# A change to a kernel

A Trainium2 kernel in Tile. Each change is traced through the code before it is run; then its result is given, and at the end why.

## The inputs

From the reference program:

~~~python
D_MODEL = 1024
BATCH = 1
SEQ = 256
DEPTH = 2
DEC_BATCH = 1
DEC_SEQ = 512
PAST_LEN = 128
HEAD_DIM = 64
N_HEADS = D_MODEL // HEAD_DIM
N_HEADS_NA = N_HEADS // 4
N_HEADS_DIL = N_HEADS - N_HEADS_NA
D_NA = N_HEADS_NA * HEAD_DIM
D_DIL = N_HEADS_DIL * HEAD_DIM
GRID_W = 64
NA_ROWS = 8
NA_COLS = 16
NA_Q_COLS = 16
NA_K_COLS = NA_Q_COLS + NA_COLS
DIL_PATTERNS = ((128, 1), (512, 4), (2048, 16))
DIL_BLOCK = 64
N_EXPERTS = 16
EXPERT_FF = D_MODEL
CAPACITY_FACTOR = 2
RMS_EPS = 1e-6
kernel_name = 'hybrid_na_dilated_ec_encoder'
_drawn_inputs = setup_inputs
def setup_inputs(seed: int = 0) -> dict:
    key = jax.random.key(seed)
    ks = jax.random.split(key, 14)
    f32 = jnp.float32
    nrm = jax.random.normal
    return {
        'x_prompt': nrm(ks[0], (BATCH, SEQ, D_MODEL), f32),
        'x_sample': nrm(ks[1], (DEC_BATCH, DEC_SEQ, D_MODEL), f32),
        'norm1': 1.0 + 0.01 * nrm(ks[2], (DEPTH, D_MODEL), f32),
        'w_in': nrm(ks[3], (DEPTH, D_MODEL, 3 * D_MODEL), f32) * D_MODEL ** -0.5,
        'rpb': 0.1 * nrm(ks[4], (DEPTH, N_HEADS_NA, 2 * NA_ROWS - 1, 2 * NA_COLS - 1), f32),
        'gain_na': 1.0 + 0.01 * nrm(ks[5], (DEPTH, D_NA), f32),
        'gain_dil': 1.0 + 0.01 * nrm(ks[6], (DEPTH, D_DIL), f32),
        'w_out': nrm(ks[7], (DEPTH, D_MODEL, D_MODEL), f32) * D_MODEL ** -0.5,
        'norm2': 1.0 + 0.01 * nrm(ks[8], (DEPTH, D_MODEL), f32),
        'w_router': nrm(ks[9], (DEPTH, D_MODEL, N_EXPERTS), f32) * D_MODEL ** -0.5,
        'w_gate': nrm(ks[10], (DEPTH, N_EXPERTS, D_MODEL, EXPERT_FF), f32) * D_MODEL ** -0.5,
        'w_up': nrm(ks[11], (DEPTH, N_EXPERTS, D_MODEL, EXPERT_FF), f32) * D_MODEL ** -0.5,
        'w_down': nrm(ks[12], (DEPTH, N_EXPERTS, EXPERT_FF, D_MODEL), f32) * EXPERT_FF ** -0.5,
        'final_norm': 1.0 + 0.01 * nrm(ks[13], (D_MODEL,), f32),
    }
def setup_inputs(seed=0):
    import zlib
    import numpy as np
    out = dict(_drawn_inputs(seed))
    spreads = {}
    factors = {'norm1': 2.983, 'gain_na': 6.731, 'gain_dil': 5.375, 'norm2': 5.581, 'final_norm': 5.495}
    for name, (base, spread) in spreads.items():
        noise = np.random.default_rng([zlib.crc32(name.encode()), seed]).standard_normal(out[name].shape)
        drawn = base * np.exp(spread * noise) if base else spread * noise
        out[name] = __import__('jax').numpy.asarray(drawn.astype(out[name].dtype))
    for name, factor in factors.items():
        out[name] = (out[name] * factor).astype(out[name].dtype)
    return out
~~~

## The kernel

This version passes the check below.

~~~python
from contextlib import ExitStack
from itertools import chain
import numpy as np
import concourse.bass as bass
import concourse.tile as tile
from concourse import mybir
F32 = mybir.dt.float32
F32R = mybir.dt.float32r
U32 = mybir.dt.uint32
AF = mybir.ActivationFunctionType
OP = mybir.AluOpType
AX = mybir.AxisListType
D = 1024
KT = D // 128
DEPTH = 2
HEADS = 16
DH = 64
NA_HEADS = 4
EXPERTS = 16
FF = 1024
EPS = 1e-6
SP, SS = 256, 512
NTOK = SS + SP
CAP_S, CAP_P = 2 * SS // EXPERTS, 2 * SP // EXPERTS
CAP = CAP_S + CAP_P
TW = 2 * SS - 128
BIG = -1.0e30
PAD = 14
UNITS = [("v", 0), ("qk", 0), ("qk", 1), ("qk", 2), ("v", 1), ("qk", 3), ("qk", 4), ("v", 2),
         ("qk", 5), ("qk", 6), ("v", 3), ("qk", 7)]
TILES = NTOK // 128
TRUNKS = ((0, SS), (SS, NTOK))
class Stream:
    def __init__(self, nc):
        self.nc = nc
        self.load, self.chunks, self.parts = [], [], {}
        self.loaded = self.split = 0
    def add(self, pool, src, parts, size, hilo, ahead):
        first = len(self.chunks)
        self.chunks += [(len(self.load), i) for i in range(parts)]
        self.load.append([pool, src, parts, size, hilo, ahead, None])
        return first
    def prefetch(self, n):
        while self.loaded < min(n, len(self.load)):
            e = self.load[self.loaded]
            e[6] = e[0]().tile([128, e[2] * e[3]], F32, name="raw")
            self.dma = self.nc.sync.dma_start(e[6], e[1])
            self.loaded += 1
    def convert(self, n):
        nc = self.nc
        while self.split < min(n, len(self.chunks)):
            g, i = self.chunks[self.split]
            self.prefetch(g + 1)
            _, _, parts, size, hilo, ahead, raw = self.load[g]
            w = raw[:, i * size:(i + 1) * size]
            hi, lo = (p.tile([128, size], F32R, name=n) for p, n in zip(hilo, ("hi", "lo")))
            nc.scalar.activation(hi, w, AF.Copy)
            nc.vector.tensor_sub(lo, w, hi.bitcast(F32))
            self.parts[self.split] = (hi, lo)
            self.split += 1
            if i == parts - 1:
                self.prefetch(g + 1 + ahead)
    def get(self, i, ahead):
        self.convert(i + 1 + ahead)
        return self.parts.pop(i)
def drain(*gens):
    for g in gens:
        for _ in g:
            pass
class Clock:
    now = 0.0
def conduct(main, sides, clock):
    due = [0.0] * len(sides)
    done = set()
    def step(i):
        d = next(sides[i], -1)
        if d == -1:
            done.add(i)
        return d
    for c in main:
        clock.now += c
        for i in range(len(sides)):
            due[i] = min(due[i] + c, 0.5)
            while due[i] > 0 and i not in done:
                d = step(i)
                if d is None or d == -1:
                    break
                due[i] -= d
    while len(done) < len(sides):
        clock.now += 0.2
        for i in range(len(sides)):
            if i not in done:
                step(i)
class Kernel:
    def __init__(self, ctx, tc, a):
        self.tc, self.nc, self.a = tc, tc.nc, a
        nc = self.nc
        self.const = ctx.enter_context(tc.tile_pool(name="const", bufs=1))
        self.dram = ctx.enter_context(tc.tile_pool(name="dram", bufs=1, space=bass.MemoryType.DRAM))
        ctx.enter_context(tc.manual_schedule())
        self.ident = self.const.tile([128, 128], F32, name="ident")
        nc.scalar.dma_start(self.ident, a["ident"])
        self.half = self.const.tile([128, 16], F32, name="half")
        nc.gpsimd.memset(self.half, -0.5)
        self.gcol = self.const.tile([128, DEPTH, KT], F32, name="gcol")
        nc.gpsimd.dma_start(self.gcol, a["gains"])
        self.wr = self.const.tile([128, DEPTH, KT, EXPERTS], F32, name="wr")
        nc.gpsimd.dma_start(self.wr, a["w_router"])
        self.xres = self.dram.tile([NTOK, D], F32, name="xres")
        self.table = self.dram.tile([NTOK, D], F32, name="table")
        self.ws = Stream(nc)
    def psum(self, tag, shape=(128, 512)):
        return self.pp.tile(list(shape), F32, name=tag, bufs=1 if tag in ("av", "o") else 2)
    def pool(self, st, name, bufs=1, side="left"):
        return st.enter_context(self.tc.tile_pool(name=name, bufs=bufs, reuse_waits="tile", side=side))
    def x_rows(self, l, t):
        return (self.a["x"] if l == 0 else self.xres)[t * 128:(t + 1) * 128]
    def rstd(self, pool, ss, n, scale):
        nc = self.nc
        v = pool.tile([128, n], F32, name="var", bufs=4)
        nc.vector.tensor_scalar(v, ss, scale, EPS, op0=OP.mult, op1=OP.add)
        r = pool.tile([128, n], F32, name="rstd", bufs=4)
        nc.gpsimd.tensor_tensor(r, v, self.half[:, :n], op=OP.pow)
        return r
    def bcast(self, pool, row, name):
        t = pool.tile([128, D], F32, name=name)
        self.nc.gpsimd.dma_start(t, bass.AP(tensor=row.tensor, offset=row.offset, ap=[[0, 128], [1, D]]))
        return t
    def norm_tile(self, pool, x, g, out):
        nc = self.nc
        ss = pool.tile([128, 1], F32, name="ss", bufs=4)
        nc.scalar.activation(out, x, AF.Square, accum_out=ss)
        r = self.rstd(pool, ss, 1, 1.0 / D)
        nc.vector.scalar_tensor_tensor(out, x, r, g, op0=OP.mult, op1=OP.mult)
    def norm1(self, l, pool, hT):
        nc = self.nc
        g = self.bcast(pool, self.a["norm1"][l:l + 1], "g1")
        xs, hs, rs = {}, {}, {}
        def load(t):
            if t < TILES:
                xs[t] = pool.tile([128, D], F32, name="x", bufs=4)
                nc.scalar.dma_start(xs[t], self.x_rows(l, t))
        def statistics(t):
            if t < TILES:
                hs[t] = pool.tile([128, D], F32, name="xn", bufs=3)
                ss = pool.tile([128, 1], F32, name="ss", bufs=4)
                nc.scalar.activation(hs[t], xs[t], AF.Square, accum_out=ss)
                rs[t] = self.rstd(pool, ss, 1, 1.0 / D)
        for t in range(4):
            load(t)
        statistics(0)
        statistics(1)
        for t in range(TILES):
            h, s = hs[t], slice(t * 128, (t + 1) * 128)
            nc.vector.scalar_tensor_tensor(h, xs[t], rs[t], g, op0=OP.mult, op1=OP.mult)
            load(t + 4)
            for b in range(2):
                p = self.psum("tp")
                for k in range(4):
                    c = (4 * b + k) * 128
                    nc.tensor.transpose(p[:, k * 128:(k + 1) * 128], h[:, c:c + 128], self.ident)
                p = p.rearrange("p (k c) -> p k c", k=4)
                ks = slice(4 * b, 4 * b + 4)
                nc.scalar.activation(hT[0][:, ks, s], p, AF.Copy)
                nc.vector.tensor_sub(hT[1][:, ks, s], p, hT[0][:, ks, s].bitcast(F32))
            statistics(t + 2)
            yield
    def x_stationary(self, p, hT, s, ws):
        nc = self.nc
        for k, (hi, lo) in enumerate(ws):
            nc.tensor.matmul(p, hT[0][:, k, s], hi, start=k == 0, stop=False)
            nc.tensor.matmul(p, hT[0][:, k, s], lo, start=False, stop=False)
            nc.tensor.matmul(p, hT[1][:, k, s], hi, start=False, stop=k == KT - 1)
            yield k
    def project(self, first, pool, hT, qk, vs, norms):
        nc = self.nc
        for n, (kind, i) in enumerate(UNITS):
            self.units = n
            c = first + 2 * n
            if kind == "qk":
                out = [pool.tile([128, NTOK], F32R, name=f"qk{j}", bufs=2) for j in range(4)]
                for a in range(2):
                    hi, lo = (w.rearrange("p (k c) -> p k c", k=KT) for w in self.ws.get(c + a, 2))
                    h, r = out[2 * a], out[2 * a + 1]
                    f = DH ** -0.5 if a == 0 else 1.0
                    for t0, t1 in TRUNKS:
                        s = slice(t0, t1)
                        p = self.psum("pj")[:, :t1 - t0]
                        for k in range(KT):
                            nc.tensor.matmul(p, hi[:, k, :], hT[0][:, k, s], start=k == 0, stop=False)
                            nc.tensor.matmul(p, hi[:, k, :], hT[1][:, k, s], start=False, stop=False)
                            nc.tensor.matmul(p, lo[:, k, :], hT[0][:, k, s], start=False, stop=k == KT - 1)
                            self.units += (t1 - t0) / NTOK / 16
                            if k < KT - 1:
                                yield (t1 - t0) / 800
                        nc.scalar.activation(h[:, s], p, AF.Copy, scale=f)
                        nc.vector.scalar_tensor_tensor(r[:, s], p, f, h[:, s].bitcast(F32),
                                                       op0=OP.mult, op1=OP.subtract)
                        if a == 1 and t1 == NTOK:
                            qk[i] = out
                        yield (t1 - t0) / 800
            else:
                ws = []
                for a in range(2):
                    hi, lo = (w.rearrange("p (k c) -> p k c", c=256) for w in self.ws.get(c + a, 1))
                    ws += [(hi[:, k, :], lo[:, k, :]) for k in range(KT // 2)]
                v = pool.tile([128, TILES, 4, 2, DH], F32R, name="v", bufs=2)
                for t in range(TILES):
                    if t == 0:
                        next(norms, None)
                    p = self.psum("pj")[:, :256]
                    for k in self.x_stationary(p, hT, slice(t * 128, (t + 1) * 128), ws):
                        if k == 1:
                            next(norms, None)
                        self.units += 1 / (KT * TILES)
                        if k < KT - 1:
                            yield 0.32
                    pv = p.rearrange("p (h d) -> p h d", h=4)
                    nc.scalar.activation(v[:, t, :, 0, :], pv, AF.Copy)
                    nc.vector.tensor_sub(v[:, t, :, 1, :], pv, v[:, t, :, 0, :].bitcast(F32))
                    if t == TILES - 1:
                        vs[i] = v
                    yield 0.32
    def mixer(self, l, pool, late, oT, pj, qk, vs, projected):
        nc = self.nc
        slots = []
        for i in range(HEADS // 2):
            slots += [(1, [2 * i, 2 * i + 1], i), (0, [2 * i], i + 0.2), (0, [2 * i + 1], i + 0.6)]
        tabs, den, e, flip, av, uT, on = {}, {}, {}, {}, {}, {}, {}
        def shape(n):
            tr, heads, y = slots[n]
            return tr, heads, len(heads), TRUNKS[tr][0], 512 // len(heads), 4 // len(heads)
        def need(kind, i):
            while (i not in qk) if kind == "qk" else (i not in vs):
                yield next(pj)
        def table(h):
            if h < HEADS and h not in tabs:
                tabs[h] = pool.tile([128, TW], F32, name="tab", bufs=3)
                nc.scalar.dma_start(tabs[h], self.a["tab_na"][l, h] if h < NA_HEADS
                                    else self.a["tab_dil"][h - NA_HEADS])
        def scores(n, i):
            tr, heads, G, t0, S, T = shape(n)
            if i == 0:
                den[n] = late.tile([128, T, G], F32, name="den", bufs=5)
            p = self.psum("s").rearrange("p (n s) -> p n s", n=G)
            x = pool.tile([128, G, S], F32, name="e", bufs=7)
            e[n, i] = x
            a, h = (0, heads[0]) if G == 1 else (i, heads[i])
            qh, ql, kh, kl = qk[h // 2]
            r = slice((h % 2) * DH, (h % 2 + 1) * DH)
            ks = slice(t0, t0 + S)
            ts = [i] if G == 1 else range(T)
            for j, t in enumerate(ts):
                s = slice(t0 + t * 128, t0 + (t + 1) * 128)
                nc.tensor.matmul(p[:, j], qh[r, s], kh[r, ks], start=True, stop=False)
                nc.tensor.matmul(p[:, j], qh[r, s], kl[r, ks], start=False, stop=False)
                nc.tensor.matmul(p[:, j], ql[r, s], kh[r, ks], start=False, stop=True)
            for j, t in enumerate(ts):
                o = SS - 128 - 128 * t
                m = pool.tile([128, 1], F32, name="m", bufs=8)
                nc.vector.tensor_tensor_reduce(out=p[:, j], in0=p[:, j], in1=tabs[h][:, o:o + S],
                                               scale=-1.0, scalar=3.0e38, op0=OP.add, op1=OP.min, accum_out=m)
                nc.scalar.activation(x[:, j], p[:, j], AF.Exp, bias=m, scale=-1.0,
                                     accum_out=den[n][:, t, a:a + 1])
        def turn(n, j):
            tr, heads, G, t0, S, T = shape(n)
            p = self.psum("tp")
            for a in range(G):
                for t in range(T):
                    w = e[n, t][:, 0] if G == 1 else e[n, a][:, t]
                    nc.tensor.transpose(p[:, a * S + t * 128:a * S + (t + 1) * 128],
                                        w[:, j * 128:(j + 1) * 128], self.ident)
            hi = pool.tile([128, 512], F32R, name="ph", bufs=2)
            lo = pool.tile([128, 512], F32R, name="pl", bufs=2)
            nc.scalar.activation(hi, p, AF.Copy)
            nc.vector.tensor_sub(lo, p, hi.bitcast(F32))
            flip[n, j] = hi, lo
        def values(n, j):
            tr, heads, G, t0, S, T = shape(n)
            if j == 0:
                av[n] = self.psum("av")
            hi, lo = flip.pop((n, j))
            for a, h in enumerate(heads):
                w = vs[h // 4][:, t0 // 128 + j, h % 4, :, :].rearrange("p a d -> p (a d)")
                s = slice(a * S, (a + 1) * S)
                nc.tensor.matmul(av[n][:, s], w, hi[:, s], start=j == 0 and a == 0, stop=False,
                                 skip_group_check=True)
                nc.tensor.matmul(av[n][:, s], w, lo[:, s], start=False, stop=j == T - 1, skip_group_check=True)
            if j == T - 1:
                ut = late.tile([DH, 512], F32, name="ut", bufs=1)
                nc.scalar.activation(ut, av[n][64:128], AF.Copy)
                for a, h in enumerate(heads):
                    if h % 2 == 0:
                        uT[tr] = late.tile([128, S], F32, name=f"uT{tr}", bufs=2 - tr)
                    s = slice(a * S, (a + 1) * S)
                    nc.vector.tensor_add(uT[tr][(h % 2) * DH:(h % 2 + 1) * DH], av[n][0:64, s], ut[:, s])
        def norm(n):
            tr, heads, G, t0, S, T = shape(n)
            p = self.psum("o")[:, :S]
            for t in range(T):
                nc.tensor.transpose(p[:, t * 128:(t + 1) * 128], uT[tr][:, t * 128:(t + 1) * 128], self.ident)
            o = late.tile([128, S], F32, name="on", bufs=1)
            nc.scalar.activation(o, p, AF.Square)
            ss = late.tile([128, 2 * T], F32, name="oss", bufs=2)
            nc.vector.tensor_reduce(ss, o.rearrange("p (g d) -> p g d", d=DH), axis=AX.X, op=OP.add)
            d2 = late.tile([128, T, 2], F32, name="od2", bufs=2)
            if G == 2:
                nc.vector.scalar_tensor_tensor(d2, den[n], EPS, den[n], op0=OP.mult, op1=OP.mult)
            else:
                for a in range(2):
                    dn = den[n - 1 + a][:, :, 0]
                    nc.vector.scalar_tensor_tensor(d2[:, :, a], dn, EPS, dn, op0=OP.mult, op1=OP.mult)
            va = late.tile([128, 2 * T], F32, name="ova", bufs=2)
            nc.vector.scalar_tensor_tensor(va, ss, 1.0 / DH, d2.rearrange("p t a -> p (t a)"),
                                           op0=OP.mult, op1=OP.add)
            r = late.tile([128, 2 * T], F32, name="or", bufs=2)
            nc.gpsimd.tensor_tensor(r, va, self.half[:, :2 * T], op=OP.pow)
            on[n] = p, r, o
        def scale(n):
            tr, heads, G, t0, S, T = shape(n)
            p, r, o = on[n]
            nc.vector.tensor_mul(o.rearrange("p (g d) -> p g d", d=DH), p.rearrange("p (g d) -> p g d", d=DH),
                                 r[:, :, None].to_broadcast([128, 2 * T, DH]))
        def back(n):
            tr, heads, G, t0, S, T = shape(n)
            i = heads[0] // 2
            o = on.pop(n)[2]
            p = self.psum("o")[:, :S]
            for t in range(T):
                nc.tensor.transpose(p[:, t * 128:(t + 1) * 128], o[:, t * 128:(t + 1) * 128], self.ident)
            nc.scalar.activation(oT[:, i, t0:t0 + S], p, AF.Copy, scale=self.gcol[:, l, i:i + 1])
        extra = []
        def fill(y, cost):
            while self.units < min(2.1 + 1.45 * y, len(UNITS) - 0.01):
                c = next(pj, None)
                if c is None:
                    break
                yield c
            if self.units > len(UNITS) - 0.01:
                if not extra:
                    yield from pj
                    extra.append(projected())
                cost *= 1.2
                while cost > 0:
                    c = next(extra[0], None)
                    if c is None:
                        break
                    cost -= c
                    yield c
        def paired(n):
            return 0 <= n < len(slots) and n % 3 != 1
        for h in range(3):
            table(h)
        N = len(slots)
        for n in range(N + 3):
            y0 = slots[n][2] if n < N else HEADS // 2
            y1 = slots[n + 1][2] if n + 1 < N else HEADS // 2
            S_, X_, A_ = [], [], []
            if n < N:
                yield from need("qk", slots[n][1][0] // 2)
                k = 2 if slots[n][0] else 4
                S_ = [(lambda i=i: scores(n, i), 0.64) for i in range(k)]
            if 0 <= n - 1 < N:
                if slots[n - 1][0] == 0:
                    table(slots[n - 1][1][0] + 3)
                yield from need("v", slots[n - 1][1][0] // 4)
                k = shape(n - 1)[5]
                X_ = [(lambda j=j: turn(n - 1, j), 0.43) for j in range(k)]
                A_ = [(lambda j=j: values(n - 1, j), 0.43) for j in range(k)]
            xa = []
            for j in range(len(X_) + 1):
                xa += X_[j:j + 1] + A_[j - 1:j] if j else X_[:1]
            B_ = [(lambda: back(n - 3), 0.3)] if paired(n - 3) else []
            N_ = [(lambda: norm(n - 2), 0.3)] if paired(n - 2) else []
            xa[1:1] = B_
            xa[3:3] = N_
            atoms = []
            m, r = len(S_), len(xa)
            done = 0
            for i in range(r + 1):
                while done < m and done * (r + 1) <= i * m:
                    atoms.append(S_[done])
                    done += 1
                if i < r:
                    atoms.append(xa[i])
            atoms += S_[done:]
            if n == N + 1:
                yield None
            if paired(n - 3):
                scale(n - 3)
            for i, (fn, c) in enumerate(atoms):
                fn()
                if n > N:
                    yield 2.0
                    continue
                yield c
                yield from fill(y0 + (y1 - y0) * (i + 1) / len(atoms), c)
    def out_split(self, pool, oT, ks, t0, t1):
        o = [pool.tile([128, len(ks), (t1 - t0) * 128], F32R, name=f"oS{len(ks)}{i}", bufs=2)
             for i in range(2)]
        src = oT[:, ks[0]:ks[-1] + 1, t0 * 128:t1 * 128]
        self.nc.scalar.activation(o[0], src, AF.Copy)
        self.nc.vector.tensor_sub(o[1], src, o[0].bitcast(F32))
        return o
    def out_load(self, l, pool, t):
        x = pool.tile([128, D], F32, name="xo", bufs=4)
        self.nc.scalar.dma_start(x, self.x_rows(l, t))
        return x
    def out_proj(self, first, o, ks, t, x):
        nc = self.nc
        s = slice(t * 128, (t + 1) * 128)
        ps = [self.psum("pj") for _ in range(2)]
        for i, k in enumerate(ks):
            if k not in self.wo:
                self.wo[k] = self.ws.get(first + k, 0)
            hi, lo = self.wo[k]
            for w, (y, a) in enumerate(((o[0], hi), (o[0], lo), (o[1], hi))):
                for b in range(2):
                    nc.tensor.matmul(ps[b], y[:, i, s], a[:, b * 512:(b + 1) * 512],
                                     start=i == 0 and w == 0, stop=i == len(ks) - 1 and w == 2)
                if i == len(ks) - 1 and w == 2:
                    for b in range(2):
                        c = slice(b * 512, (b + 1) * 512)
                        nc.vector.tensor_add(x[:, c], x[:, c], ps[b])
                yield 0.43
    def settle(self, pool, g, t, x, hs, clock):
        nc = self.nc
        nc.sync.dma_start(self.xres[t * 128:(t + 1) * 128], x)
        h = pool.tile([128, D], F32, name="h2", bufs=3)
        ss = pool.tile([128, 1], F32, name="ss", bufs=4)
        nc.scalar.activation(h, x, AF.Square, accum_out=ss)
        yield
        r = self.rstd(pool, ss, 1, 1.0 / D)
        yield
        nc.vector.scalar_tensor_tensor(h, x, r, g, op0=OP.mult, op1=OP.mult)
        nc.sync.dma_start(self.table[t * 128:(t + 1) * 128], h)
        hs[t] = h, clock.now
    def router(self, l, tr, pool, hs, route, clock):
        nc = self.nc
        t0, t1 = TRUNKS[tr]
        S, T = t1 - t0, (t1 - t0) // 128
        def wait(since, lag):
            while clock.now < since + lag:
                yield None
        lg = pool.tile([128, T, EXPERTS], F32, name=f"lg{tr}")
        for t in range(T):
            while t0 // 128 + t not in hs:
                yield None
            h, since = hs[t0 // 128 + t]
            yield from wait(since, 1.5)
            hT = pool.tile([128, KT, 128], F32, name="h2T", bufs=2)
            for b in range(2):
                p = self.psum("tp")
                for k in range(4):
                    c = (4 * b + k) * 128
                    nc.tensor.transpose(p[:, k * 128:(k + 1) * 128], h[:, c:c + 128], self.ident)
                dst = hT[:, 4 * b:4 * b + 4, :]
                src = p.rearrange("p (k c) -> p k c", k=4)
                if b:
                    nc.scalar.activation(dst, src, AF.Copy)
                else:
                    nc.vector.tensor_copy(dst, src)
                yield 0.43
            yield from wait(clock.now, 1.2)
            p = self.psum("o", (EXPERTS, 128))
            for k in range(KT):
                nc.tensor.matmul(p, self.wr[:, l, k, :], hT[:, k, :], start=k == 0, stop=k == KT - 1)
                if k == 3:
                    yield 0.85
            q = pool.tile([EXPERTS, 128], F32, name="lgT", bufs=2)
            nc.vector.tensor_copy(q, p)
            yield 0.85
            yield from wait(clock.now, 0.4)
            p = self.psum("av", (128, EXPERTS))
            nc.tensor.transpose(p, q, self.ident[:EXPERTS, :EXPERTS])
            nc.vector.tensor_copy(lg[:, t, :], p)
            yield 0.1
        mx = pool.tile([128, T], F32, name=f"rmx{tr}")
        nc.vector.tensor_reduce(mx, lg, axis=AX.X, op=OP.max)
        e = pool.tile([128, T, EXPERTS], F32, name=f"re{tr}")
        nc.vector.tensor_tensor(e, lg, mx[:, :, None].to_broadcast([128, T, EXPERTS]), op=OP.subtract)
        nc.scalar.activation(e, e, AF.Exp)
        sm = pool.tile([128, T], F32, name=f"rsm{tr}")
        nc.vector.tensor_reduce(sm, e, axis=AX.X, op=OP.add)
        nc.vector.reciprocal(sm, sm)
        nc.vector.tensor_mul(e, e, sm[:, :, None].to_broadcast([128, T, EXPERTS]))
        yield 0.1
        yield from wait(clock.now, 1.2)
        p = self.psum("tp")
        for t in range(T):
            nc.tensor.transpose(p[:EXPERTS, t * 128:(t + 1) * 128], e[:, t, :], self.ident)
        gv, iv = route
        c0, n = (0, CAP_S) if tr == 0 else (CAP_S, CAP_P)
        ix = pool.tile([EXPERTS, n], U32, name=f"ix{tr}")
        yield 0.3
        aff = pool.tile([EXPERTS, S], F32, name=f"aff{tr}")
        nc.vector.tensor_copy(aff, p[:EXPERTS, :S])
        for i in range(n // 8):
            v = gv[:, c0 + 8 * i:c0 + 8 * i + 8]
            nc.vector.max(v, aff)
            nc.vector.max_index(ix[:, 8 * i:8 * i + 8], v, aff)
            if i + 1 < n // 8:
                nc.vector.match_replace(aff, v, aff, -1.0)
            yield 1.8 if tr == 0 else 1.0
        nc.vector.tensor_scalar(iv[:, c0:c0 + n], ix, float(t0), None, op0=OP.add)
    def experts(self, l, first, pool, gT, iT, loads):
        nc = self.nc
        xT, sil, hT = {}, {}, {}
        def gather(e):
            x = pool.tile([CAP, D], F32, name="xe", bufs=2)
            nc.gpsimd.indirect_dma_start(out=x, out_offset=None, in_=self.table,
                                         in_offset=bass.IndirectOffsetOnAxis(ap=iT[:, e:e + 1], axis=0))
            return x
        def flip(x, name):
            hi = pool.tile([128, KT, CAP], F32R, name=name + "h", bufs=2 if name == "x" else 1)
            lo = pool.tile([128, KT, CAP], F32R, name=name + "l", bufs=2 if name == "x" else 1)
            for b in range(2):
                p = self.pp.tile([128, 4, CAP], F32, name="tp", bufs=2)
                for k in range(4):
                    c = (4 * b + k) * 128
                    nc.tensor.transpose(p[:, k, :], x[:, c:c + 128], self.ident[:CAP, :CAP])
                s = slice(4 * b, 4 * b + 4)
                nc.scalar.activation(hi[:, s, :], p, AF.Copy)
                nc.vector.tensor_sub(lo[:, s, :], p, hi[:, s, :].bitcast(F32))
            return hi, lo
        def product(c, x, ps):
            for i in range(4):
                hi, lo = self.ws.get(c + i, 2)
                for kk in range(2):
                    k = 2 * i + kk
                    for w, (y, a) in enumerate(((x[0], hi), (x[0], lo), (x[1], hi))):
                        for b in range(2):
                            o = kk * D + b * 512
                            nc.tensor.matmul(ps[b], y[:, k, :], a[:, o:o + 512], start=k == 0 and w == 0,
                                             stop=k == KT - 1 and w == 2)
                yield i
        def acc(tag):
            return [self.pp.tile([CAP, 512], F32, name=tag + str(b)) for b in range(2)]
        xe = {0: gather(0), 1: gather(1)}
        self.ws.prefetch(loads + 3)
        xT[0] = flip(xe.pop(0), "x")
        c = first
        ups = None
        for e in range(EXPERTS + 1):
            if e < EXPERTS:
                gp = acc("g")
                if 1 < e + 1 < EXPERTS:
                    xe[e + 1] = gather(e + 1)
                for i in product(c, xT[e], gp):
                    if i == 0 and e > 0:
                        hT[e - 1] = flip(hid, "h")
                c += 4
                sl = pool.tile([CAP, FF], F32, name="sil", bufs=1)
                for b in range(2):
                    nc.scalar.activation(sl[:, b * 512:(b + 1) * 512], gp[b], AF.Silu)
            else:
                hT[e - 1] = flip(hid, "h")
            if e > 0:
                dp = acc("d")
                for i in product(c, hT[e - 1], dp):
                    if i == 1 and e + 1 < EXPERTS:
                        xT[e + 1] = flip(xe.pop(e + 1), "x")
                c += 4
                y = pool.tile([CAP, D], F32, name="ye", bufs=2)
                for b in range(2):
                    nc.scalar.activation(y[:, b * 512:(b + 1) * 512], dp[b], AF.Copy, scale=gT[:, e - 1:e])
                nc.gpsimd.indirect_dma_start(
                    out=self.xres, out_offset=bass.IndirectOffsetOnAxis(ap=iT[:, e - 1:e], axis=0),
                    in_=y, in_offset=None, compute_op=OP.add)
            elif EXPERTS > 1:
                xT[1] = flip(xe.pop(1), "x")
            if e < EXPERTS:
                up = acc("u")
                for i in product(c, xT[e], up):
                    pass
                c += 4
                hid = pool.tile([CAP, FF], F32, name="hid", bufs=1)
                for b in range(2):
                    s = slice(b * 512, (b + 1) * 512)
                    nc.vector.tensor_mul(hid[:, s], up[b], sl[:, s])
    def layer(self, l):
        nc, tc, a = self.nc, self.tc, self.a
        with ExitStack() as lay:
            hie = []
            small = self.pool(lay, "route")
            gv = small.tile([EXPERTS, CAP], F32, name="gv")
            iv = small.tile([EXPERTS, CAP], F32, name="iv")
            gT = small.tile([CAP, EXPERTS], F32, name="gT")
            iT = small.tile([CAP, EXPERTS], U32, name="iT")
            late = self.pool(lay, "late")
            er = lay.enter_context(ExitStack())
            with ExitStack() as mx:
                self.pp = mx.enter_context(tc.tile_pool(name="ps", bufs=2, space=bass.MemoryType.PSUM,
                                                        reuse_waits="tile"))
                rs = mx.enter_context(ExitStack())
                oT = self.pool(rs, "oT", 1, "right").tile([128, KT, NTOK], F32, name="oT")
                raw = self.pool(rs, "rawm", 3, "right")
                hilo = self.pool(rs, "hilom", 3, "right")
                sh, so = (rs.enter_context(ExitStack()) for _ in range(2))
                sa = mx.enter_context(ExitStack())
                f = [self.ws.add(lambda: raw, a["w_in"][l, i], 1, 1024, (hilo, hilo), 2) for i in range(2 * len(UNITS))]
                self.ws.prefetch(len(self.ws.load) - 2 * len(UNITS) + 3)
                self.ws.convert(f[0] + 2)
                hp = self.pool(sh, "hT", 1, "right")
                hT = [hp.tile([128, KT, NTOK], F32R, name=f"hT{i}") for i in range(2)]
                qk, vs = {}, {}
                heads = self.pool(sa, "heads", 2)
                with ExitStack() as s:
                    pj = self.project(f[0], heads, hT, qk, vs, self.norm1(l, self.pool(s, "nrm"), hT))
                    while 0 not in vs:
                        next(pj)
                fo = len(self.ws.chunks)
                self.wo, xs, hs, xp, op = {}, {}, {}, [], []
                A, B = range(6), range(6, KT)
                def projected():
                    sh.close()
                    hi2 = self.pool(so, "hiloo", 3, "right")
                    for k in range(6):
                        self.ws.add(lambda: raw, a["w_out"][l, k], 1, 1024, (hilo, hilo) if k < 3 else (hi2, hi2), 2)
                    xp.append(self.pool(so, "xo", 1, "right"))
                    op.append(self.pool(so, "oS", 1, "right"))
                    return head[0]
                def early(ts):
                    o = self.out_split(op[0], oT, A, ts[0], ts[0] + 1)
                    for t, u in zip(ts, ts[1:] + [None]):
                        xs[t] = self.out_load(l, xp[0], t)
                        for i, c in enumerate(self.out_proj(fo, o, A, 0, xs[t])):
                            if i == 8 and u is not None:
                                nxt = self.out_split(op[0], oT, A, u, u + 1)
                            yield c
                        if u is not None:
                            o = nxt
                head = [early([4, 5, 0, 1])]
                rest = self.mixer(l, self.pool(sa, "att", 2), late, oT, pj, qk, vs, projected)
                for c in rest:
                    if c is None:
                        break
                sa.close()
                rawe = [self.pool(er, "rawe0")]
                with ExitStack() as s:
                    rt = self.pool(s, "rt")
                    g = self.bcast(rt, a["norm2"][l:l + 1], "g2")
                    hi3 = self.pool(rs, "hilor", 2, "right")
                    for k in range(6, KT):
                        self.ws.add(lambda: raw, a["w_out"][l, k], 1, 1024, (hi3, hi3), 1)
                    ne = len(self.ws.load)
                    fe = self.expert_loads(l, rawe, hie)
                    clock = Clock()
                    waits = []
                    def go():
                        for w in waits:
                            next(w, None)
                    def final(t, steps=0):
                        o = self.out_split(rt, oT, B, t, t + 1)
                        yield from self.out_proj(fo, o, B, 0, xs[t])
                        go()
                        w = self.settle(rt, g, t, xs[t], hs, clock)
                        next(w)
                        waits.append(w)
                    def out():
                        yield from head[0]
                        yield from final(4)
                        yield from final(5)
                        for i, c in enumerate(early([2, 3])):
                            if i in (3, 6):
                                go()
                            yield c
                        drain(rest)
                        for t in range(4):
                            yield from final(t)
                        for _ in range(2):
                            yield 1.0
                            go()
                        rs.close()
                        rawe.extend(self.pool(er, f"rawe{i}", 1, "right") for i in (1, 2))
                        hie.extend(self.pool(er, n, 3, "right") for n in ("hie", "loe"))
                        self.ws.prefetch(ne + 2)
                    sides = [rest] + [self.router(l, tr, rt, hs, (gv, iv), clock) for tr in range(2)]
                    conduct(out(), sides, clock)
                p = self.psum("tp")
                nc.tensor.transpose(p[:CAP, 0:EXPERTS], gv, self.ident[:EXPERTS, :EXPERTS])
                nc.tensor.transpose(p[:CAP, EXPERTS:2 * EXPERTS], iv, self.ident[:EXPERTS, :EXPERTS])
                nc.vector.tensor_copy(gT, p[:CAP, 0:EXPERTS])
                nc.vector.tensor_copy(iT, p[:CAP, EXPERTS:2 * EXPERTS])
            with ExitStack() as ex:
                self.pp = ex.enter_context(tc.tile_pool(name="pe", bufs=1, space=bass.MemoryType.PSUM,
                                                        reuse_waits="tile"))
                self.ws.convert(fe + 2)
                self.experts(l, fe, self.pool(ex, "act"), gT, iT, ne)
    def expert_loads(self, l, raw, hilo):
        order = [("w_gate", 0), ("w_up", 0)]
        for e in range(1, EXPERTS):
            order += [("w_gate", e), ("w_down", e - 1), ("w_up", e)]
        order.append(("w_down", EXPERTS - 1))
        return [self.ws.add(lambda i=i: raw[i % 3], self.a[n][l, e], 4, 2048, hilo, 2)
                for i, (n, e) in enumerate(order)][0]
    def final(self):
        nc, tc = self.nc, self.tc
        with tc.tile_pool(name="fin", bufs=2, reuse_waits="tile") as pool:
            g = self.bcast(pool, self.a["final_norm"], "gf")
            for t in range(NTOK // 128):
                x = pool.tile([128, D], F32, name="x", bufs=3)
                nc.sync.dma_start(x, self.xres[t * 128:(t + 1) * 128])
                h = pool.tile([128, D], F32, name="xn", bufs=3)
                self.norm_tile(pool, x, g, h)
                o = self.a["y_sample"][t * 128:(t + 1) * 128] if t < SS // 128 else \
                    self.a["y_prompt"][t * 128 - SS:(t + 1) * 128 - SS]
                nc.scalar.dma_start(o, h)
def build(tc, aps):
    with ExitStack() as ctx:
        k = Kernel(ctx, tc, aps)
        for l in range(DEPTH):
            k.layer(l)
        k.final()
def alibi_slopes(n):
    import math
    def pow2(m):
        start = 2.0 ** (-8.0 / m)
        return [start ** (i + 1) for i in range(m)]
    if math.log2(n).is_integer():
        s = pow2(n)
    else:
        c = 2 ** int(math.floor(math.log2(n)))
        s = pow2(c) + pow2(2 * c)[0::2][:n - c]
    return np.asarray(s, dtype=np.float32)
def dilated_table():
    d = np.abs(np.arange(128)[:, None] - np.arange(TW)[None, :] + (SS - 128))
    c = (d <= 64).astype(np.int32) + ((d % 4 == 0) & (d <= 256)) + ((d % 16 == 0) & (d <= 1024))
    log = np.where(c > 0, np.log(np.maximum(c, 1)), 0.0).astype(np.float32)
    s = alibi_slopes(HEADS - NA_HEADS)
    b = -s[:, None, None] * d.astype(np.float32)[None] + log[None]
    return np.where(c[None] > 0, b, np.float32(BIG)).astype(np.float32)
def na_table(rpb):
    p, j = np.arange(128)[:, None], np.arange(TW)[None, :] - (SS - 128)
    ro = j // 64 - p // 64
    qc, kc = p % 64, j % 64
    w0 = np.clip(qc - 8, 0, 48)
    ok = (kc >= w0) & (kc < w0 + 16)
    t = rpb[:, :, np.clip(ro + 7, 0, 14), np.clip(kc - qc + 15, 0, 30)]
    out = np.full(t.shape, BIG, np.float32)
    out[:, :, ok] = t[:, :, ok]
    return out
def layout(i):
    A = {k: np.asarray(v) for k, v in i.items()}
    w = A["w_in"].reshape(DEPTH, KT, 128, 3 * D)
    units = np.empty((DEPTH, 2 * len(UNITS), 128, 1024), np.float32)
    for n, (kind, u) in enumerate(UNITS):
        for h in range(2):
            if kind == "v":
                b = w[:, 4 * h:4 * h + 4, :, 2 * D + 256 * u:2 * D + 256 * (u + 1)]
            else:
                b = w[:, :, :, h * D + 128 * u:h * D + 128 * (u + 1)]
            units[:, 2 * n + h] = b.transpose(0, 2, 1, 3).reshape(DEPTH, 128, 1024)
    wo = A["w_out"].reshape(DEPTH, KT, 128, D)
    out = {
        "x": np.concatenate([A["x_sample"].reshape(SS, D), A["x_prompt"].reshape(SP, D)]),
        "w_in": units, "w_out": wo,
        "tab_na": na_table(A["rpb"]), "tab_dil": dilated_table(),
        "ident": np.eye(128, dtype=np.float32),
        "norm1": A["norm1"], "norm2": A["norm2"], "final_norm": A["final_norm"].reshape(1, D),
        "gains": np.concatenate([A["gain_na"], A["gain_dil"]], 1).reshape(DEPTH, KT, 128).transpose(2, 0, 1),
        "w_router": A["w_router"].reshape(DEPTH, KT, 128, EXPERTS).transpose(2, 0, 1, 3),
    }
    for n in ("w_gate", "w_up", "w_down"):
        out[n] = A[n].reshape(DEPTH, EXPERTS, KT, 128, D).transpose(0, 1, 3, 2, 4).reshape(
            DEPTH, EXPERTS, 128, KT * D)
    return {k: np.ascontiguousarray(v) for k, v in out.items()}
def kernel(**inputs):
    import concourse.bacc as bacc
    from concourse.bass_utils import run_bass_kernel_spmd
    arrays = layout(inputs)
    nc = bacc.Bacc("TRN2", target_bir_lowering=False, num_devices=1)
    aps = {}
    for n, v in arrays.items():
        aps[n] = nc.dram_tensor(f"in_{n}", v.shape, mybir.dt.from_np(v.dtype), kind="ExternalInput").ap()
    aps["y_prompt"] = nc.dram_tensor("y_prompt", (SP, D), F32, kind="ExternalOutput").ap()
    aps["y_sample"] = nc.dram_tensor("y_sample", (SS, D), F32, kind="ExternalOutput").ap()
    with tile.TileContext(nc) as tc:
        build(tc, aps)
    r = run_bass_kernel_spmd(nc, [{f"in_{n}": v for n, v in arrays.items()}], core_ids=[0])
    y = r.results[0]
    return y["y_prompt"].reshape(1, SP, D), y["y_sample"].reshape(1, SS, D)
~~~

## The check

Each version is built for the chip and then run in the instruction-level simulator with its race detector on. The run must end, and the outputs must be finite and agree with the reference within bounds. A version can fail by a data race, a semaphore race, a deadlock, NaN or inf, wrong values, a read of memory that it has not written, or a refusal by the build. The simulator fills memory that was never written with NaN and refuses most reads of bytes that still belong to an earlier tile. Tile gives a tile its slot at its first write; tiles of one tag take their slots in the order in which the code first writes them, while other ready work may be reordered; a deadlock over slots is found when the kernel is built. The race detector takes semaphore waits and drains, with what follows from them, as order. Queue order serves between TensorE's matmuls and transposes, except in the row-tile case below; on another engine it does not order a compute instruction's write after an earlier compute instruction's read, whatever the distance. It also counts as data races, when nothing orders them, two engines on one PSUM bank and 32-partition quadrant, reads included; two matmuls from different row tiles of one tiling mode into one bank and quadrant; and two Pool instructions in which different Q7 cores both read or both write the same 16 partitions, the cores being counted from each operand's start partition. A wait on an engine's compute instruction covers its earlier compute instructions. Most reads of SBUF or PSUM bytes last written under another tensor's name are refused, padding included.

## Change 1, to the kernel above

~~~diff
--- before.py
+++ after.py
@@ -25,7 +25,7 @@
 CAP = CAP_S + CAP_P
 TW = 2 * SS - 128
 BIG = -1.0e30
-PAD = 14
+SPREAD = 0.75
 UNITS = [("v", 0), ("qk", 0), ("qk", 1), ("qk", 2), ("v", 1), ("qk", 3), ("qk", 4), ("v", 2),
          ("qk", 5), ("qk", 6), ("v", 3), ("qk", 7)]
 TILES = NTOK // 128
@@ -146,23 +146,28 @@
                 ss = pool.tile([128, 1], F32, name="ss", bufs=4)
                 nc.scalar.activation(hs[t], xs[t], AF.Square, accum_out=ss)
                 rs[t] = self.rstd(pool, ss, 1, 1.0 / D)
+        def normalize(t):
+            if t < TILES:
+                nc.vector.scalar_tensor_tensor(hs[t], xs[t], rs[t], g, op0=OP.mult, op1=OP.mult)
+                load(t + 4)
+        def turn(t, b):
+            p = self.psum("tp")
+            for k in range(4):
+                c = (4 * b + k) * 128
+                nc.tensor.transpose(p[:, k * 128:(k + 1) * 128], hs[t][:, c:c + 128], self.ident)
+            p = p.rearrange("p (k c) -> p k c", k=4)
+            ks, s = slice(4 * b, 4 * b + 4), slice(t * 128, (t + 1) * 128)
+            nc.scalar.activation(hT[0][:, ks, s], p, AF.Copy)
+            nc.vector.tensor_sub(hT[1][:, ks, s], p, hT[0][:, ks, s].bitcast(F32))
         for t in range(4):
             load(t)
         statistics(0)
         statistics(1)
+        normalize(0)
         for t in range(TILES):
-            h, s = hs[t], slice(t * 128, (t + 1) * 128)
-            nc.vector.scalar_tensor_tensor(h, xs[t], rs[t], g, op0=OP.mult, op1=OP.mult)
-            load(t + 4)
-            for b in range(2):
-                p = self.psum("tp")
-                for k in range(4):
-                    c = (4 * b + k) * 128
-                    nc.tensor.transpose(p[:, k * 128:(k + 1) * 128], h[:, c:c + 128], self.ident)
-                p = p.rearrange("p (k c) -> p k c", k=4)
-                ks = slice(4 * b, 4 * b + 4)
-                nc.scalar.activation(hT[0][:, ks, s], p, AF.Copy)
-                nc.vector.tensor_sub(hT[1][:, ks, s], p, hT[0][:, ks, s].bitcast(F32))
+            turn(t, 0)
+            normalize(t + 1)
+            turn(t, 1)
             statistics(t + 2)
             yield
     def x_stationary(self, p, hT, s, ws):
@@ -180,7 +185,7 @@
             if kind == "qk":
                 out = [pool.tile([128, NTOK], F32R, name=f"qk{j}", bufs=2) for j in range(4)]
                 for a in range(2):
-                    hi, lo = (w.rearrange("p (k c) -> p k c", k=KT) for w in self.ws.get(c + a, 2))
+                    hi, lo = (w.rearrange("p (k c) -> p k c", k=KT) for w in self.ws.get(c + a, 0))
                     h, r = out[2 * a], out[2 * a + 1]
                     f = DH ** -0.5 if a == 0 else 1.0
                     for t0, t1 in TRUNKS:
@@ -191,6 +196,8 @@
                             nc.tensor.matmul(p, hi[:, k, :], hT[1][:, k, s], start=False, stop=False)
                             nc.tensor.matmul(p, lo[:, k, :], hT[0][:, k, s], start=False, stop=k == KT - 1)
                             self.units += (t1 - t0) / NTOK / 16
+                            if t0 == 0 and k in (2, 5):
+                                self.ws.convert(min(c + a + 2 + k // 5, first + 2 * len(UNITS)))
                             if k < KT - 1:
                                 yield (t1 - t0) / 800
                         nc.scalar.activation(h[:, s], p, AF.Copy, scale=f)
@@ -202,12 +209,14 @@
             else:
                 ws = []
                 for a in range(2):
-                    hi, lo = (w.rearrange("p (k c) -> p k c", c=256) for w in self.ws.get(c + a, 1))
+                    hi, lo = (w.rearrange("p (k c) -> p k c", c=256) for w in self.ws.get(c + a, 0))
                     ws += [(hi[:, k, :], lo[:, k, :]) for k in range(KT // 2)]
                 v = pool.tile([128, TILES, 4, 2, DH], F32R, name="v", bufs=2)
                 for t in range(TILES):
                     if t == 0:
                         next(norms, None)
+                    if t == 2:
+                        self.ws.convert(c + 3)
                     p = self.psum("pj")[:, :256]
                     for k in self.x_stationary(p, hT, slice(t * 128, (t + 1) * 128), ws):
                         if k == 1:
@@ -243,7 +252,7 @@
             if i == 0:
                 den[n] = late.tile([128, T, G], F32, name="den", bufs=5)
             p = self.psum("s").rearrange("p (n s) -> p n s", n=G)
-            x = pool.tile([128, G, S], F32, name="e", bufs=7)
+            x = pool.tile([128, G, S], F32, name="e", bufs=8)
             e[n, i] = x
             a, h = (0, heads[0]) if G == 1 else (i, heads[i])
             qh, ql, kh, kl = qk[h // 2]
@@ -378,7 +387,7 @@
             m, r = len(S_), len(xa)
             done = 0
             for i in range(r + 1):
-                while done < m and done * (r + 1) <= i * m:
+                while done < m and done * (r + 1) * SPREAD <= i * m:
                     atoms.append(S_[done])
                     done += 1
                 if i < r:
~~~

### Trace

1. The hunks, in order.
   - `PAD` goes, `SPREAD = 0.75` comes.
   - `norm1` gets `normalize` and `turn`. Tile t+1 is normalised, and `load(t + 5)` issued, between the two transpose halves of tile t. Tags x (4), xn (3), tp (2).
   - The qk units call `get(c + a, 0)` and convert at k = 2 and 5. Tags hi/lo (3) and raw (3).
   - The v units call `get(c + a, 0)` and convert at t == 2.
   - Tag `e` goes from 7 to 8 slots.
   - `SPREAD` places score atoms earlier among turn/value atoms.

2. Names. No printed line reads `PAD`. In `norm1`, `turn` is local and separate from the mixer's. Operands and engines are those of the old body: transposes to PSUM, ScalarE and VectorE evacuation.

3. Could `normalize` read a missing statistic or reuse a live x slot? Before the loop: loads 0..3, statistics 0 and 1, normalize(0), then load(4) into x0's slot, whose Square and scaling are both emitted. Trip 0: turn(0,0), normalize(1), load(5) into x1's slot, turn(0,1), statistics(2). Trip 3: normalize(4) uses rs[4] from trip 2, and load(8) is guarded off. Trip 5: normalize(6) and statistics(7) are guarded. Every rs exists.

4. xn has three slots. Trip 0 ends with hs 0, 1, 2 live. Trip 1 writes hs[3] into hs[0]'s slot after turn(0,1) was emitted. The rstd tag has four slots for at most three live values.

5. Can the ScalarE queue jam on the moved load? `load(5)` is on that queue and waits for VectorE's normalize(1). That follows turn(0,0)'s `tensor_sub`, which waits on a ScalarE copy issued before the load. No cycle.

6. Is hT ready for the first v unit? The generator still yields once per tile. At t == 0 it advances before the matmuls and again at k == 1, so tile t+1 is written before its turn. Six yields are used up by t = 4, before the nrm pool closes.

7. hi/lo slots, qk unit with chunks c and c+1.
   - a = 0, k = 2: `convert(c + 2)` covers c+1.
   - a = 0, k = 5: `convert(c + 3)` adds c+2. Live are c, c+1, c+2: three.
   - a = 1, k = 2: nothing new. k = 5: `convert(c + 4)` adds c+3 in c's slot, whose last matmul was emitted in a = 0. Live are c+1, c+2, c+3.

8. v unit: c and c+1 live, then `convert(c + 3)` adds c+2 in the third slot. The following qk unit has its first chunk; its second comes from `convert` at k = 2, after the v matmuls. The last v unit has c = first + 20, giving first + 23. The last qk unit is capped at first + 24. The first unit's chunks come from `self.ws.convert(f[0] + 2)`. raw: after chunk g is converted, g+1..g+3 may be loaded, three slots, with g read.

9. `SPREAD`: is every score emitted once? `while done < m` bounds it and `atoms += S_[done:]` adds the rest. With r = 0 the first enters at i = 0, the rest after. With m = 4, r = 9 the factor is 7.5, so scores enter at i = 0, 2, 4, 6; old: 0, 3, 5, 8.

10. e slots. Each turn of slot n-1 reads all its e tiles, so up to four stay live until the last turn. Slot n adds at most four. Slot n-2 is finished in the previous trip. The maximum is 8, the new count. With 7 the earlier fourth score could have been a problem; the count covers it.

11. The heads pool holds two qk sets, so qk[2] takes qk[0]'s slots. Is it written before the scores of head 1 (n = 2) are issued? Unit 3's first write comes once the fill target passes 3.29, y ≈ 0.82, which falls after atom 7 of 13 (y = 0.846, target 3.327). New order: S0 x0 x1 S1 x2 x3 S2 x4 x5 S3, so S3 is atom 9, after that write. ScalarE then waits for S3's matmuls. TensorE has only x5 = values(1) and a few projection matmuls before S3. The flip of values(1) was issued before the write, the second pj slot serves trunk 1, and S3's PSUM slot was freed by S1's exp. TensorE reaches S3, and the wait clears. S3 was atom 11 before, so the margin grew.

12. Later sets. qk[4] (unit 6) is first written at y ≈ 2.89. In trip n = 8, r = 10, the factor is 8.25 and S3 is atom 10 of 14. After atom 9 the target is 6.284, under 6.2917, so the write follows S3. qk[6] needs y ≈ 4.96, later still in its trip. qk[3], qk[5], qk[7] come after their readers' trips. v[2] is written near y = 3.48, while v[0]'s last values end by 2.2; v[3] near 5.55 against 4.2.

13. `early` reads oT blocks 0..5. The projection ends near y = 6.82, in trip 20; back(17), the last of block 5, is atom 2 there. Written first.

14. Order among turn, values, norm and back is unchanged, so tags tp, av, o and on keep their sequences. den needs at most four of five slots.

15. Space. Growth is 2048 bytes, and the tightest point is after `projected()` with att open.
   - Left: const 1664, route 896, late 9632, heads 49152, att 10752 + 16384 + 256 + 8192 = 35584. Sum 96928.
   - Right: oT 24576, rawm 12288, hilom 24576, hiloo 24576, xo 16384, oS 12288. Sum 114688.
   - Total 211616 against the about 208 KiB that the Trainium skill's SBUF page leaves after the descriptor scratch. Free: about 1,200 bytes, with small tiles rounded up to 32. It fits narrowly.

16. New accesses between engines are all on tracked tiles, and no new PSUM bank or semaphore is introduced. The riskiest point is qk[2]'s write into qk[0]'s slots before head 1's last score; it closes because TensorE reaches that score without needing the blocked queue. The e count is closed by `bufs=8`. The remaining doubt is the margin of about 1,200 bytes. The forecast is a pass.

Verdict before the run: it passes the check (chance of passing: 87 in 100).

### Result

The version passed the check.

## Why change 1 passed

A near version deadlocked:

~~~text
DeadlockException: Deadlock detected!
Tile raw_3817 (needed by I-3818, InstDMACopy from kernel.py::47) is waiting for a slot of tag 'raw' (without tag= or offset=, a tile's tag is its name) of pool 'rawm' (bufs=3); all of that tag's slots are held by raw_3749, raw_3770, raw_3792.
Tile e_3781 (needed by I-3787, InstActivation from kernel.py::272) is waiting for a slot of tag 'e' (without tag= or offset=, a tile's tag is its name) of pool 'att' (bufs=7); all of that tag's slots are held by e_3478, e_3516, e_3547, e_3589, e_3622, e_3669, e_3711.
If the tiles on a line above must be live at the same time, raise bufs= for their tag or give some of them another tag.
[cut]
~~~

From that version to this one:

~~~diff
--- before.py
+++ after.py
@@ -253,5 +253,5 @@
                 den[n] = late.tile([128, T, G], F32, name="den", bufs=5)
             p = self.psum("s").rearrange("p (n s) -> p n s", n=G)
-            x = pool.tile([128, G, S], F32, name="e", bufs=7)
+            x = pool.tile([128, G, S], F32, name="e", bufs=8)
             e[n, i] = x
             a, h = (0, heads[0]) if G == 1 else (i, heads[i])
~~~

The nearest breaking point is the fourth score of a sample-trunk slot that follows another one. `turn` reads all four `e` tiles of slot n-1 on every call, so none is free until `turn(n - 1, 3)`. With `SPREAD = 0.75` the fourth score enters before xa[6] when r = 9, or before xa[7] when r = 10. In each case that atom is the last turn. Eight tiles are then live: four old, four new. `name="e", bufs=8` holds them.

The near version had seven slots. Its message fits this count: `e_3781` waits for its slot at an exp, and seven `e` tiles hold all of the tag. Without `SPREAD` the fourth score came at i = 8 or 9, after the last turn, so seven sufficed in the passing kernel.

The cycle is likely this: ScalarE stops at that exp, and the conversions and PSUM evacuations behind it do not run. Projection matmuls issued before the last turn then keep TensorE from reaching the transposes that free a slot. `raw_3817` waiting with three `raw` tiles held fits stalled conversions. The message does not print TensorE's wait. The rule is from the check and the code: a slot taken at first write, queues followed in order.

On a chip. No chip run of this version is shown, and a pass in the simulator leaves that open.

The trace in hindsight. The forecast was right. Step 10 decided it: four old and four new `e` tiles make eight, the new count. It left "could have been a problem" untested. The last turn is xa[6] or xa[7], just behind the fourth score, and the near version's run settles that seven slots deadlock.

Step 8 is false in "g+1..g+3 may be loaded". With `ahead` 2, `self.prefetch(g + 1 + ahead)` loads through g+2, so only g+1 and g+2 lie beyond g. Three raw slots still suffice.

The recount of step 15 gives 211616 bytes and about 1,200 free, and the successful build settles that doubt. The pass also settles, for the simulator, step 11's doubt about qk[2].

To carry over. When atoms of a manually scheduled pipeline are moved earlier, place each allocating atom against the atom that releases the oldest tile of its tag, and count the tiles live between them against `bufs`.
